# A change to a kernel

A Trainium2 kernel in raw Bass. Each change is traced through the code before it is run; then its result is given, and at the end why.

## The inputs

From the reference program:

~~~python
D_MODEL = 1024
BATCH = 1
SEQ = 1024
DEPTH = 1
CHUNK = 64
WINDOW = 128
WIN_CHUNKS = WINDOW // CHUNK
HEAD_DIM = 64
N_Q_HEADS = 8
N_KV_HEADS = 2
GQA_GROUP = N_Q_HEADS // N_KV_HEADS
ATTN_WIDTH = N_Q_HEADS * HEAD_DIM
KV_WIDTH = N_KV_HEADS * HEAD_DIM
ROPE_THETA = 10000.0
SSM_WIDTH = D_MODEL // 2
SSM_GROUP = 16
SSM_GROUPS = SSM_WIDTH // SSM_GROUP
SSM_STATE = 64
DT_MIN = 0.001
DT_MAX = 0.1
MEM_LEN = 256
X_HEADS = 4
X_HEAD_DIM = 128
X_WIDTH = X_HEADS * X_HEAD_DIM
N_BRANCH = 3
D_FF = 4 * D_MODEL
EPS = 1e-6
NEG_INF = -1e30
_IN_SIZES = [ATTN_WIDTH, KV_WIDTH, KV_WIDTH, SSM_WIDTH, X_WIDTH, N_BRANCH * D_MODEL]
_IN_SPLITS = [int(v) for v in np.cumsum(_IN_SIZES)[:-1]]
IN_COLS = int(sum(_IN_SIZES))
kernel_name = 'chunk_causal_hybrid_swa_s5_memxattn_block'
~~~

The reference program's inputs, by name, type and shape:

~~~text
x: float32 [1, 1024, 1024]
mem: float32 [1, 256, 1024]
positions: int32 [1, 1024]
g_mix_pre: float32 [1, 1024]
g_mix_post: float32 [1, 1024]
g_mem: float32 [1, 1024]
g_mlp_pre: float32 [1, 1024]
g_mlp_post: float32 [1, 1024]
sinks: float32 [1, 8]
w_in: float32 [1, 1024, 4864]
w_mem_kv: float32 [1, 1024, 1024]
ssm_A_re: float32 [1, 32, 64]
ssm_A_im: float32 [1, 32, 64]
ssm_log_dt: float32 [1, 32]
ssm_B_re: float32 [1, 32, 64, 16]
ssm_B_im: float32 [1, 32, 64, 16]
ssm_C_re: float32 [1, 32, 16, 64]
ssm_C_im: float32 [1, 32, 16, 64]
ssm_D: float32 [1, 512]
w_glu: float32 [1, 512, 1024]
w_branch_attn: float32 [1, 512, 1024]
w_branch_ssm: float32 [1, 512, 1024]
w_branch_mem: float32 [1, 512, 1024]
w_out: float32 [1, 1024, 1024]
w_up: float32 [1, 1024, 4096]
w_down: float32 [1, 4096, 1024]
~~~

## The kernel

This version passes the check below. Parts that the changes do not touch are left out, as marked.

~~~python
from contextlib import ExitStack, contextmanager
import numpy as np
import concourse.bass as bass
from concourse import mybir
P = 128
D = 1024
L = 1024
KT = D // P
NT = L // P
MEM = 256
HD = 64
CH = 64
NCH = L // CH
# ... lines 14 to 18 left out
STEP = 8
NC8 = L // STEP
# ... lines 21 to 25 left out
UNIT = 2048
# ... lines 27 to 39 left out
RSQRT_SEED = float(0x5F3759DF)
MAGIC = 12582912.0
def _chunks_of(value, bits, n):
    out = []
    for _ in range(n - 1):
        e = int(np.floor(np.log2(abs(value))))
        c = float(np.floor(value / 2.0 ** (e - bits + 1)) * 2.0 ** (e - bits + 1))
        out.append(c)
        value -= c
    return out + [float(np.float32(value))]
TWO_PI = _chunks_of(2 * np.pi, 8, 4)
LN2 = _chunks_of(np.log(2.0), 12, 2)
PI_DOWN = float(np.float32(3.1415925))
# ... lines 53 to 64 left out
    if part < 2:
        return part if g == 0 else 2 + 3 * (g - 1) + part
    return 4 + 3 * g if g < 7 else 23
def spv_event(g, part):
    if part < 2:
# ... lines 70 to 75 stand in the diff
PAIR_EVENTS = [["uP2"] + DOWN_A, ["uP5", "uP3"] + DOWN_A, ["uP1", "uP6"] + DOWN_B, ["uP7", "uP4"] + DOWN_B]
def tile_of(t):
    return (t + 4) % 8
def gate_piece(gp):
    return gp // 16, gp % 16 // 2, gp % 2
def out_event(kind, t, e):
    if kind == "h" and t > 5:
        return FIRST["upA"] + 2 + 3 * (t - 6) + e
    return FIRST["out"] + 2 * OUT_ORDER.index(f"{kind}{t}") + e
# ... lines 85 to 88 left out
def hybrid_layer(nc, a, out):
    f32, f32r, i32 = mybir.dt.float32, mybir.dt.float32r, mybir.dt.int32
    ALU, ACT, AX = mybir.AluOpType, mybir.ActivationFunctionType, mybir.AxisListType
    add, sub, mul = ALU.add, ALU.subtract, ALU.mult
    ctx = ExitStack()
    with ctx:
        def sb(name, shape, dt=f32, stack=ctx):
            return stack.enter_context(nc.sbuf_tensor(name, shape, dt))
        def sem(name):
            return ctx.enter_context(nc.semaphore(name))
# ... lines 99 to 104 left out
        stat = sb("stat", [P, 8])
        rs = sb("rs", [P, 10])
        sumsq = sb("sumsq", [P, 40])
        mx = sb("mx", [P, 64])
# ... lines 109 to 116 left out
        raw = sb("raw", [P, 2, UNIT])
        whi = sb("whi", [P, 2, UNIT], f32r)
        wlo = sb("wlo", [P, 2, UNIT], f32r)
        hThi = sb("hThi", [P, KT, L], f32r)
        hTlo = sb("hTlo", [P, KT, L], f32r)
        tok = sb("tok", [P, 4096])
        yst = sb("yst", [P, 4, 512])
        yst2 = yst[:, 0:2, :]
        second = yst[:, 2:4, :].rearrange("p a b -> p (a b)")
# ... lines 126 to 132 left out
        with ExitStack() as att:
# ... lines 134 to 139 left out
            kT = sb("kT", [P, L], f32, att)
            vT = sb("vT", [P, L], f32, att)
            with overlay() as ov:
                memT = ov("memT", [P, KT, MEM])
                xst = ov("xst", [P, 5, D])
                hst = ov("hst", [P, 2, D])
                gpre = ov("gpre", [P, D])
                gmem = ov("gmem", [P, D])
                gload, gT, ones = gmem[0:KT, 0:P], gmem[:, P:P + KT], gmem[:, 2 * P:3 * P]
                diag, scale = gmem[:, 3 * P:5 * P], gmem[:, 5 * P:7 * P]
                junk = ov("junk", [P, D])
            with overlay() as ov:
# ... lines 152 to 156 left out
                with overlay() as ov2:
                    cosT = ov2("cosT", [P, L])
                    sinT = ov2("sinT", [P, L])
# ... lines 160 to 180 left out
        with overlay() as ov:
            yhi = ov("yhi", [P, BT, L], f32r)
            ylo = ov("ylo", [P, BT, L], f32r)
            acc = ov("acc", [P, KT, L])
# ... lines 185 to 189 left out
        xtile = lambda idx: xst[:, idx % 9, :] if idx % 9 < 5 else tok[:, (idx % 9 - 5) * D:(idx % 9 - 4) * D]
        def mem_w(s):
            halves = [kT[:, :], vT[:, :]] if s == 2 else                 [(raw[:, s, :] if s < 2 else yst[:, :, :].rearrange("p a b -> p (a b)"))[:, h * 1024:h * 1024 + 1024] for h in range(2)]
            return [v.rearrange("p (k c) -> p k c", k=KT // 2) for v in halves]
        qwin = tok[:, :].rearrange("p (a n h c) -> p a h n c", a=2, n=NCH, h=2)
        qflat = tok[:, :].rearrange("p (a n x) -> p a n x", a=2, n=NCH)
        uc = tok[:, :].rearrange("p (g i c) -> p g i c", g=32, i=STEP)
        gl = [t[:, :, :, :].rearrange("p a b c -> p (a b) c") for t in (E, v5, z5, xs)]
        craw = z5[:, :, :, :].rearrange("p a r (d x) -> p a r d x", d=2)
# ... lines 199 to 205 stand in the diff
        bank_full = [sem(f"bank_full{b}") for b in range(8)]
        bank_free = [sem(f"bank_free{b}") for b in range(8)]
        w_loaded = [sem(f"w_loaded{s}") for s in range(2)]
        mem_w_in = [sem(f"mem_w_in{s}") for s in range(4)]
# ... lines 210 to 238 left out
        x_back, x1_made, x1_sent, h2_made = [sem("x_back0"), sem("x_back1")], sem("x1_made"), sem("x1_sent"), sem("h2_made")
# ... lines 240 to 246 left out
        pair_full = [sem(f"pair_full{k}") for k in range(4)]
        pair_free = [sem(f"pair_free{k}") for k in range(4)]
        turn_in = [sem(f"turn_in{h}") for h in range(2)]
        kept_in = [sem(f"kept_in{h}") for h in range(2)]
# ... lines 251 to 258 stand in the diff
        def wait_free(eng, n, it=0, per=0):
            if n >= 8:
                eng.wait_ge(bank_free[n % 8], n // 8 + it * (per // 8))
        def wait_full(eng, n, it=0, per=0):
            eng.wait_ge(bank_full[n % 8], n // 8 + 1 + it * (per // 8))
        def wait_taken(eng, n, it=0, per=0):
            eng.wait_ge(bank_free[n % 8], n // 8 + 1 + it * (per // 8))
        def parts(u):
            if u in (U_OUT + 2, U_OUT + 3):
                h = slice(2 * (u - U_OUT - 2), 2 * (u - U_OUT - 2) + 2)
                return [y[:, h, :].rearrange("p a b -> p (a b)") for y in (yhi, ylo)]
            return [w[:, u % 2, :] for w in (whi, wlo)]
        def prep_hi(act, u, n_before, it=0, per=0, ev=0):
# ... lines 272 to 275 left out
            nc.scalar.activation(parts(u)[0], raw[:, u % 2, :], ACT.Copy).then_inc(w_hi, 1)
        def prep_lo(dve, u, it=0, per=0):
            hi, lo = parts(u)
            dve.wait_ge(w_hi, u + 1 - U_QX + it * per)
            nc.vector.tensor_tensor(lo, raw[:, u % 2, :], hi.bitcast(f32), sub).then_inc(w_lo, 1)
# ... lines 281 to 287 left out
        h_dram = nc.dram_tensor("h_scratch", (5, 2, P, 4, 512), f32r, kind="Internal").ap()
        S_T1, S_T2, S_T4, S_B11, S_T3 = range(5)
        f_quad = {"A11": tok[:, 0:1024].rearrange("p (c t) -> p c t", c=2), "A12": tok[:, 1024:2048].rearrange("p (c t) -> p c t", c=2),
                  "A21": yst[:, 0:2, :], "A22": yst[:, 2:4, :]}
        f_quad.update(S1=scr[:, :, :], S2=f_quad["A21"], S3=f_quad["A11"], S4=f_quad["A12"])
        common = tok[:, 2048:4096].rearrange("p (t c) -> p t c", t=4)
        def raw_half(slot, k):
            return raw[:, slot, 1024 * k:1024 * k + 1024]
# ... lines 296 to 321 left out
        tok_part = [tok[:, 1024 * i:1024 * i + 1024].rearrange("p (k t) -> p k t", k=2) for i in range(4)]
# ... lines 323 to 326 left out
        def step_sum(i):
            which, half = STEPS[i]
            return tok_part[{S_T3: half, S_T2: half, S_T1: 2, S_T4: 3}[which]]
        def step_space(eng, i):
            if i > 0:
# ... lines 332 to 337 stand in the diff
                if u in (U_QX, U_QX + 1):
                    wait_full(sp, mem_event(u - U_QX, 1))
                elif u > U_QX:
                    sp.wait_ge(w_lo, u - 1 - U_QX + it * per)
                for dst, src in pieces:
                    sp.dma_start(dst, src).then_inc(w_loaded[u % 2], 16)
            def cols(u, src, kt=KT):
                v = raw[:, u % 2, :].rearrange("p (k c) -> p k c", k=kt)
# ... lines 346 to 348 left out
            for idx in range(2):
                sp.dma_start(xst[:, idx, :], a["mem"][0][idx * P:(idx + 1) * P, :]).then_inc(mem_in[idx], 16)
            w_in, x = a["w_in"][0], a["x"][0].rearrange("(c i) d -> i c d", i=STEP)
            def x_tile(idx):
                if idx == 9:
                    wait_full(sp, norm_event(0, 1))
                    sp.wait_ge(square_sum, 1)
                sp.dma_start(xtile(idx), x[idx - 2]).then_inc(tile_in[idx % 9], 16)
            for s in range(4):
                src = a["w_mem_kv"][0][:, s * 256:(s + 1) * 256].rearrange("(k p) c -> p k c", p=P)
                for h, v in enumerate(mem_w(s)):
                    sp.dma_start(v, src[:, 4 * h:4 * h + 4, :]).then_inc(mem_w_in[s], 16)
                for idx in (2 * s + 2, 2 * s + 3):
                    x_tile(idx)
                if s == 0:
                    sp.dma_start(gpre[:, :], a["g_mix_pre"][0].partition_broadcast(P)).then_inc(gain2_in, 16)
            for s in range(2):
                load(U_QX + s, cols(U_QX + s, w_in[:, C_QX + s * 256:C_QX + (s + 1) * 256]))
            for s in range(2):
                u = U_Q + s
                v = raw[:, u % 2, :].rearrange("p (k i j c) -> p k i j c", k=KT, i=2, j=2)
# ... lines 370 to 376 left out
            def kernel_matrix(r):
                for g in range(2):
                    wait_taken(sp, FIRST[f"s5m{r}"] + g)
                for pr in range(RP):
                    sp.dma_start(k_dram[r, pr].rearrange("g c x -> c g x"), kst[32 * pr + SG:32 * pr + 2 * SG, :, :]).then_inc(k_stored, 16)
                if r:
                    for e in range(2):
                        wait_full(sp, FIRST[f"s5y{r - 1}"] + e)
                sp.wait_ge(k_stored, 16 * RP * (r + 1))
                src = k_dram[r].rearrange("q g c x -> c (q g) x")
                for j in range(STEP):
                    sp.dma_start(Mt[SG * j:SG * j + SG, :, SG * j:P], src[:, :, 0:P - SG * j]).then_inc(k_loaded, 16)
# ... lines 389 to 392 left out
            for s in range(2):
                u = U_MERGE_A + s
                v = raw[:, u % 2, :].rearrange("p (k c) -> p k c", k=BT)
                load(u, [(v[64 * j:64 * j + 64, :, :], a["w_branch_attn"][0][256 * j:256 * j + 256, s * 512:s * 512 + 512]
                          .rearrange("(k p) c -> p k c", p=HD)) for j in range(2)])
            for s in range(2):
                u = U_GLU + s
                v = raw[:, u % 2, :].rearrange("p (k h c) -> p k h c", k=BT, h=2)
# ... lines 401 to 405 left out
            for s, c in enumerate((1, 0, 2, 3)):
                load(U_OUT + s, cols(U_OUT + s, a["w_out"][0][:, c * 256:(c + 1) * 256]))
            up, down = a["w_up"][0], a["w_down"][0]
            def unit_load(slot, pieces, count):
                sp.wait_ge(w_lo, count)
                for dst, source in pieces:
                    sp.dma_start(dst, source).then_inc(w_loaded[slot], 16)
# ... lines 413 to 416 left out
            for s, pieces in enumerate((up_unit(0, 0), up_unit(1, 0), down_unit(0, 0), down_unit(1, 0), up_unit(0, 1), up_unit(1, 1))):
# ... lines 418 to 422 left out
                unit_load(UP0, units[0], w_count(5, m))
                unit_load(UP1, units[1], w_count(6, m))
                if not last:
                    unit_load(UP1, units[3], w_count(11, m))
                    unit_load(UP0, units[2], w_count(13, m))
# ... lines 428 to 444 stand in the diff
            g.memset(ident[:, :], 0.0).then_inc(consts, 1)
            g.memset(halfpi[:, :], float(np.float32(np.pi / 2))).then_inc(consts, 1)
            pool.wait_ge(consts, 2)
            g.affine_select(out=ident[:, :], in_=ident[:, :], compare_op=ALU.not_equal, fill=1.0, base=0,
# ... lines 449 to 451 left out
            x = a["x"][0].rearrange("(c i) d -> i c d", i=STEP)
            pool.wait_ge(tile_in[7], 16)
            for k, name in enumerate(("ssm_A_re", "ssm_A_im")):
# ... lines 455 to 459 left out
            g.dma_start(stat[:, 7:8], a["inv_freq"]).then_inc(pos_in, 16)
# ... lines 461 to 477 left out
            for k, name in enumerate(("ssm_B_re", "ssm_B_im")):
                g.dma_start(sB[:, k, :, :], a[name][0].rearrange("(k g) p c -> (g p) k c", g=2)).then_inc(s5_in, 16)
            for k, name in enumerate(("ssm_C_re", "ssm_C_im")):
# ... lines 481 to 492 left out
            def y_piece(pc):
# ... lines 494 to 496 left out
                g.dma_start(yst[:, k, :], y_dram[b, k, :, half * 512:half * 512 + 512]).then_inc(y_loaded[k], 16)
            def gate_back(i):
# ... lines 499 to 501 left out
                g.dma_start(tok[:, (i % 4) * L:(i % 4 + 1) * L], g_dram[b, i % 8]).then_inc(gate_in[i % 4], 16)
# ... lines 503 to 528 left out
            yx = yst[:, :, :].rearrange("p (s a) c -> p s (a c)", s=2)
            def x_load(t):
                g.dma_start(yx[:, t % 2, :], x[t]).then_inc(x_back[t % 2], 16)
            pool.wait_ge(y_lo, 24)
            x_load(0)
            x_load(1)
            pool.wait_ge(merged, 42)
            g.dma_start(tok[:, 0:D], a["g_mix_post"][0].partition_broadcast(P)).then_inc(post_gains, 16)
            pool.wait_ge(merged, 44)
# ... lines 538 to 544 stand in the diff
                    x_load(t + 2)
            g.memset(acc[:, :, :], 0.0).then_inc(acc_zero, 1)
            pool.wait_ge(h2_made, NT)
            for e in range(2):
                wait_taken(pool, out_event("h", 7, e))
            def h_back(which, k, dsts, landed):
                for hl, dst in enumerate(dsts):
# ... lines 552 to 560 left out
            for k in range(2):
                for hl, y in enumerate((hThi, hTlo)):
                    g.dma_start(h_dram[S_B11, hl, :, 2 * k:2 * k + 2, :], h_quarter(y, 0, 0)[:, 2 * k:2 * k + 2, :]).then_inc(turn_in[k], 16)
            for i, (which, half) in enumerate(STEPS):
# ... lines 565 to 583 left out
                for k in range(2):
                    h_back(S_T2, k, kept2, kept_in)
            for m in range(6):
                streams(m, False)
            streams(6, True)
# ... lines 589 to 604 stand in the diff
            def copy_out(n, dst, src=None):
                wait_full(act, n)
                A.activation(dst, banks[n % 8][:, :] if src is None else src, ACT.Copy).then_inc(bank_free[n % 8], 1)
            def square(idx):
                if idx < 2:
# ... lines 610 to 615 left out
            def norm_hi(idx):
                for e in range(2):
                    n = norm_event(idx, e)
                    wait_full(act, n)
                    A.activation(hThi[:, 4 * e:4 * e + 4, (idx - 2) * P:(idx - 1) * P],
                                 banks[n % 8][:, :].rearrange("p (k t) -> p k t", k=4), ACT.Copy).then_inc(split_hi, 1)
            def memory(s, i):
                n = mem_event(s, i)
                wait_full(act, n)
                A.activation(vm[:, i, (s - 2) * 256:(s - 1) * 256], banks[n % 8][:, 0:256], ACT.Copy, scale=rs[:, i:i + 1])\
                    .then_inc(bank_free[n % 8], 1)
            tokq = tok[:, :].rearrange("p (i t) -> p i t", i=4)
            A.dma_start(gload, a["g_mem"][0].rearrange("(k p) -> k p", p=P)).then_inc(gains_in, 16)
            for idx in range(6):
                if idx == 4:
                    copy_out(SCALE_EVENT, scale, banks[SCALE_EVENT][:, 0:256])
# ... lines 632 to 647 left out
            A.activation(sload[:, 2, :].rearrange("k (g p) -> k g p", g=2), ldt[:, :].unsqueeze(2).to_broadcast([NPAIR, 2, ST]),
                         ACT.Copy).then_inc(s5_dt, 1)
            for s in range(2):
# ... lines 651 to 655 left out
                if s == 0:
# ... lines 657 to 660 left out
                    A.activation(cosT[:, :], cosT[:, :], ACT.Sin, scale=-1.0, bias=halfpi[:, 0:1]).then_inc(trig_done, 1)
                    for m in range(4):
                        rows = slice(32 * m, 32 * m + 32)
                        ins = A.activation(sinT[rows, :], sinT[rows, :], ACT.Sin, scale=1.0 if m % 2 else -1.0)
                    ins.then_inc(trig_done, 1)
            act.wait_ge(s5_trig, 1)
            A.activation(small[:, 5, :], small[:, 5, :], ACT.Sin, scale=-1.0, bias=halfpi[:, 0:1]).then_inc(s5_trig_done, 1)
            A.activation(small[:, 4, :], small[:, 4, :], ACT.Sin).then_inc(s5_trig_done, 1)
            for i, e in enumerate(X_ORDER):
                wait_taken(act, FIRST["xsc"] + i)
                A.activation(prob[:, e, :], prob[:, e, :], ACT.Exp).then_inc(x_exp, 1)
            A.activation(vm_hi[:, :, :], vm[:, :, :], ACT.Copy).then_inc(vm_high, 1)
            def turn(i):
# ... lines 674 to 681 left out
                for m in range(4):
                    to, at = slice(32 * m, 32 * m + 32), slice(32 * (m ^ 1), 32 * (m ^ 1) + 32)
                    ins = A.activation(dst[to], src[at], ACT.Copy)
                ins.then_inc(turned, 1)
            for s in range(2):
                n0 = FIRST["q"] + 4 * s
                prep_hi(act, U_Q + s + 1, n0 - 1)
                for i in range(2):
                    for half in range(2):
                        n = n0 + 2 * i + half
                        copy_out(n, qwin[:, s, i, :, :].rearrange("p n (c j) -> p j n c", j=STEP)[:, 4 * half:4 * half + 4, :, :],
# ... lines 693 to 698 left out
            for half in range(2):
                n = n0 + half
                copy_out(n, kT[:, :].rearrange("p (c j) -> p j c", j=STEP)[:, 4 * half:4 * half + 4, :],
# ... lines 702 to 706 left out
            def p_hi_of(q):
                for m in range(2):
                    n = FIRST["xpv"] + pv_event(q, m)
                    wait_full(act, n)
                    A.activation(pT_hi[:, q % 2, m, :], banks[n % 8][:, :], ACT.Copy).then_inc(p_high, 1)
# ... lines 712 to 748 left out
            for i in range(STEP):
# ... lines 750 to 757 left out
            for ri in range(2):
# ... lines 759 to 761 left out
                A.activation(cpk[0:64, ri, :, :], src[0:64, 0, :, :], ACT.Copy)
                A.activation(cpk[64:P, ri, :, :], src[64:P, 1, :, :], ACT.Copy).then_inc(bank_free[n % 8], 1)
# ... lines 764 to 775 left out
            def y_piece(pc, hi):
                half, k = pc % 8 // 4, pc % 4
                act.wait_ge(y_loaded[k], 16 * (pc // 4 + 1))
                if pc < 8:
                    A.activation(hi[:, k, :].rearrange("p (j c) -> p c j", j=STEP)[:, 64 * half:64 * half + 64, :],
                                 yst[:, k, :].rearrange("p (c j) -> p c j", j=STEP), ACT.Copy).then_inc(y_hi, 1)
                else:
                    A.activation(hi[:, k, half * 512:half * 512 + 512], yst[:, k, :], ACT.Copy).then_inc(y_hi, 1)
# ... lines 784 to 795 left out
            for e in range(8):
# ... lines 797 to 799 left out
                A.activation(dst, banks[n % 8][:, :].rearrange("p (i c) -> p i c", i=4), ACT.Copy).then_inc(split_hi, 1)
# ... lines 801 to 806 left out
            for s in range(2):
                n0 = FIRST["glu"] + 8 * s
                prep_hi(act, U_GLU + s + 1, n0 - 1)
                for j in range(4):
# ... lines 811 to 814 left out
                    A.activation(yhi[:, 2 * s + j // 2, (j % 2) * 512:(j % 2) * 512 + 512], yst[:, j, :], ACT.Copy).then_inc(y_hi, 1)
            for s in range(2):
                prep_hi(act, U_MERGE_M + s + 1, FIRST["mergeM"] + 8 * s - 1)
            for s in range(2):
                prep_hi(act, U_MERGE_S + s + 1, FIRST["mergeS"] + 8 * s - 1)
                for k in range(4 * s, 4 * s + 4):
# ... lines 821 to 825 left out
                    A.activation(hThi[:, k, :], acc[:, k, :], ACT.Copy).then_inc(m_hi, 1)
            A.activation(parts(U_OUT + 1)[0][:, 1024:UNIT], raw[:, (U_OUT + 1) % 2, 1024:UNIT], ACT.Copy).then_inc(w_hi, 1)
            for s in range(2, 4):
                prep_hi(act, U_OUT + s, FIRST["out"] - 1)
            yx = yst[:, :, :].rearrange("p (s a) c -> p s (a c)", s=2)
            flat = scr[:, :, :].rearrange("p a c -> p (a c)")
            squares = {"o": 0, "x": 0}
            def square2(kind, src, column):
# ... lines 834 to 837 left out
                squares[kind] += 1
                A.activation(flat, src, ACT.Square, accum_out=sumsq[:, column:column + 1]).then_inc(sq_o if kind == "o" else sq_x, 1)
            def square_o(t):
                square2("o", acc[:, t, :], 10 + t)
            def h2_hi(t):
                for e in range(2):
                    n = out_event("h", t, e)
                    wait_full(act, n)
                    A.activation(hThi[:, 4 * e:4 * e + 4, t * P:(t + 1) * P],
                                 banks[n % 8][:, :].rearrange("p (k t) -> p k t", k=4), ACT.Copy).then_inc(split_hi, 1)
            def square_x(t):
                act.wait_ge(x1_made, t + 1)
                square2("x", yx[:, t % 2, :], 18 + t)
            for step in OUT_ORDER[:-2]:
# ... lines 852 to 863 left out
                else:
                    h2_hi(t)
                    if t == 5:
                        square_x(NT - 1)
            def step_high(i):
# ... lines 869 to 872 left out
                A.activation(staged(i)[0], step_sum(i), ACT.Copy).then_inc(step_hi, 1)
            def plain_mlp():
                for pc, (s, c, h) in enumerate(UP_FIRST):
# ... lines 876 to 880 left out
                    if pc == 0:
                        act.wait_ge(sq_o, NT)
                        act.wait_ge(sq_x, NT)
# ... lines 884 to 886 left out
                    A.activation(yhi[:, 2 * s + c, h * 512:h * 512 + 512], yst[:, pc % 4, :], ACT.Copy).then_inc(f_hi, 1)
# ... lines 888 to 892 left out
            def w_hi_of(j, m):
                source, place = W_PARTS[j]
                A.activation(w_slot(whi, place), source, ACT.Copy).then_inc(w_hi, 1)
            def f_hi_of(name, q):
                A.activation(y_place(yhi, q), f_quad[name], ACT.Copy).then_inc(f_hi, 1)
            def take(name, m, dst):
                pair_ready(act, name, m)
                A.activation(dst, pair_banks(pair_of(name, 1)), ACT.Copy).then_inc(pair_free[pair_of(name, 1)], 1)
            def diff(count, m):
                act.wait_ge(diffs_made, count + 8 * m)
            def sums(count, m):
                act.wait_ge(sums_made, count + 4 * m)
            def squares(count, m):
                act.wait_ge(f_sq, 8 + count + 2 * m)
# ... lines 907 to 911 left out
            def up_phase(m, last):
# ... lines 913 to 925 left out
                if last:
# ... lines 927 to 930 left out
                    A.activation(whi[:, UP0, 0:1024], raw_half(UP0, 0), ACT.Copy).then_inc(w_hi, 1)
                    pair_ready(act, "uP3", m)
                    A.activation(whi[:, UP0, 1024:2048], raw_half(UP0, 1), ACT.Copy).then_inc(w_hi, 1)
# ... lines 934 to 937 left out
                    A.activation(whi[:, UP1, :], raw[:, UP1, :], ACT.Copy).then_inc(w_hi, 1)
# ... lines 939 to 989 left out
            for i, (t, s) in enumerate(LAST_DOWN):
                wait_taken(act, n_last + i)
                if i < 2:
                    act.wait_ge(sq_o, NT)
                    act.wait_ge(sq_x, NT)
                else:
                    act.wait_ge(sq_f, i - 1)
# ... lines 997 to 1002 stand in the diff
            issued = [0]
            def mark(ins):
                issued[0] += 1
                ins.then_inc(chain, 1)
            def settle():
                dve.wait_ge(chain, issued[0])
            def do(ins):
                mark(ins)
                settle()
            def rstd(src):
                mark(V.tensor_scalar(stat[:, 0:1], src, 1.0 / D, EPS, mul, add))
                mark(V.tensor_scalar(stat[:, 3:4], src, -0.5 / D, -0.5 * EPS, mul, add))
                settle()
                do(V.tensor_scalar(stat[:, 1:2].bitcast(i32), stat[:, 0:1].bitcast(i32), -0.5, RSQRT_SEED, mul, add))
                for _ in range(3):
                    do(V.scalar_tensor_tensor(out=stat[:, 2:3], in0=stat[:, 1:2], scalar=stat[:, 3:4], in1=stat[:, 1:2], op0=mul, op1=mul))
                    do(V.scalar_tensor_tensor(out=stat[:, 1:2], in0=stat[:, 2:3], scalar=1.5, in1=stat[:, 1:2], op0=add, op1=mul))
            def reduce_angle(x, k):
                do(V.tensor_scalar(k, x, float(np.float32(1 / (2 * np.pi))), MAGIC, mul, add))
# ... lines 1022 to 1026 left out
            def cmul(o, x, y, t):
                mark(V.tensor_tensor(t[0], x[0], y[0], mul))
                mark(V.tensor_tensor(t[1], x[1], y[1], mul))
                mark(V.tensor_tensor(t[2], x[0], y[1], mul))
                mark(V.tensor_tensor(t[3], x[1], y[0], mul))
                settle()
                mark(V.tensor_tensor(o[0], t[0], t[1], sub))
                mark(V.tensor_tensor(o[1], t[2], t[3], add))
                settle()
            def rstd2(pair):
                c = slice(2 * pair, 2 * pair + 2)
                y, v, nv, t = rs[:, c], stat[:, 0:2], stat[:, 2:4], stat[:, 4:6]
                dve.wait_ge(square_sum, 2 * pair + 2)
                mark(V.tensor_scalar(v, sumsq[:, c], 1.0 / D, EPS, mul, add))
                mark(V.tensor_scalar(nv, sumsq[:, c], -0.5 / D, -0.5 * EPS, mul, add))
                settle()
                do(V.tensor_scalar(y.bitcast(i32), v.bitcast(i32), -0.5, RSQRT_SEED, mul, add))
                for _ in range(3):
                    do(V.tensor_tensor(t, y, y, mul))
                    do(V.tensor_tensor(t, t, nv, mul))
                    do(V.scalar_tensor_tensor(out=y, in0=t, scalar=1.5, in1=y, op0=add, op1=mul))
            def norm_h(idx):
# ... lines 1049 to 1053 left out
                V.scalar_tensor_tensor(out=hst[:, idx % 2, :], in0=xtile(idx), scalar=rs[:, idx:idx + 1],
                                       in1=gpre[:, :], op0=mul, op1=mul).then_inc(h_made, 1)
            def norm_lo(idx):
                for e in range(2):
                    n = norm_event(idx, e)
                    sl = (slice(None), slice(4 * e, 4 * e + 4), slice((idx - 2) * P, (idx - 1) * P))
# ... lines 1060 to 1062 left out
            def scaled_keys(s, i):
                n = mem_event(s, i)
                wait_full(dve, n)
                V.tensor_tensor(kmT[:, 2 * s + i, :], banks[n % 8][:, 0:256], scale, mul).then_inc(bank_free[n % 8], 1)
# ... lines 1067 to 1077 left out
            for i in range(2):
                V.tensor_scalar(diag[:, i * P:(i + 1) * P], ident[:, :], rs[:, i:i + 1], None, mul).then_inc(diag_made, 1)
# ... lines 1080 to 1099 left out
            do(V.tensor_scalar(sinT[:, :], yst2[:, :, :].rearrange("p a b -> p (a b)").bitcast(i32), stat[:, 7:8], None, mul))
            reduce_angle(sinT[:, :], cosT[:, :])
            dve.sem_inc(trig_arg, 1)
            sm = [small[:, k, :] for k in range(12)]
            def exp_exact(o, x, t):
                k, r, pw = t
                do(V.tensor_scalar(r, x, 200.0, -200.0, ALU.min, ALU.max))
                do(V.tensor_scalar(k, r, float(np.float32(1 / np.log(2.0))), MAGIC, mul, add))
# ... lines 1108 to 1125 left out
            dve.sem_inc(s5_trig, 1)
            exp_exact(sm[6], sm[6], sm[1:4])
            prep_lo(dve, U_QX + 2)
            XS = float(P) ** -0.5
            for i, e in enumerate(X_ORDER):
# ... lines 1131 to 1133 left out
                m2 = mx[:, 2 * e:2 * e + 2]
# ... lines 1135 to 1153 left out
            def rope(i):
                e = ROPE[i]
                half = slice((e % 2) * 512, (e % 2) * 512 + 512)
# ... lines 1157 to 1159 left out
                mark(V.tensor_tensor(scr[:, i % 2, :], scr[:, i % 2, :], sinT[:, half], mul))
                mark(V.tensor_tensor(qk, qk, by_chunk(cosT[:, half]), mul))
# ... lines 1162 to 1167 left out
            for i in range(2, 7):
                rope(i)
                if i > 4:
                    n = FIRST["kv"] + i - 3
                    wait_full(dve, n)
                    V.tensor_copy(vT[:, :].rearrange("p (c j) -> p j c", j=STEP)[:, 4 * i - 20:4 * i - 16, :],
# ... lines 1174 to 1183 left out
            for e in range(16):
# ... lines 1185 to 1201 left out
                for lo, hi, nk in parts:
                    ins = V.scalar_tensor_tensor(out=pe4[:, lo:hi, 0:nk], in0=ps[:, lo:hi, 0:nk], scalar=SS,
# ... lines 1204 to 1207 left out
            def s_normalise(e):
# ... lines 1209 to 1216 left out
                for lo, hi, nk in parts:
                    ins = V.tensor_tensor(pe4[:, lo:hi, 0:nk], pe4[:, lo:hi, 0:nk],
# ... lines 1219 to 1282 left out
            def make_x(r):
# ... lines 1284 to 1287 left out
                dve.sem_inc(s5_x, 1)
# ... lines 1289 to 1291 left out
            for r in range(4):
# ... lines 1293 to 1307 left out
                dve.sem_inc(s5_ca, 1)
# ... lines 1309 to 1318 left out
                for e in range(2):
# ... lines 1320 to 1329 left out
                    dve.sem_inc(bank_free[n % 8], 1)
# ... lines 1331 to 1340 left out
                dve.sem_inc(s5_xs, 1)
# ... lines 1342 to 1353 left out
            def y_piece(pc, hi, lo):
                half, k = pc % 8 // 4, pc % 4
                dve.wait_ge(y_hi, pc + 1)
                if pc < 8:
                    h, l = (y[:, k, :].rearrange("p (j c) -> p c j", j=STEP)[:, 64 * half:64 * half + 64, :] for y in (hi, lo))
                    V.tensor_tensor(l, yst[:, k, :].rearrange("p (c j) -> p c j", j=STEP), h.bitcast(f32), sub).then_inc(y_lo, 1)
                else:
                    h = slice(half * 512, half * 512 + 512)
                    V.tensor_tensor(lo[:, k, h], yst[:, k, :], hi[:, k, h].bitcast(f32), sub).then_inc(y_lo, 1)
# ... lines 1363 to 1369 left out
            for s in range(2):
                prep_lo(dve, U_MERGE_A + s + 1)
                for j in range(8):
# ... lines 1373 to 1379 left out
                    dve.sem_inc(bank_free[n % 8], 1)
                    if s:
                        y_piece(8 + j, hThi[:, 4:8, :], hTlo[:, 4:8, :])
            for s in range(2):
                prep_lo(dve, U_GLU + s + 1)
                for j in range(4):
# ... lines 1386 to 1389 left out
                    V.tensor_tensor(yst[:, j, :], banks[n % 8][:, :], scr[:, j % 2, :], mul).then_inc(bank_free[n % 8], 1)
                    dve.wait_ge(y_hi, 16 + 4 * s + j + 1)
                    V.tensor_tensor(ylo[:, 2 * s + j // 2, h], yst[:, j, :], yhi[:, 2 * s + j // 2, h].bitcast(f32), sub).then_inc(y_lo, 1)
# ... lines 1393 to 1413 left out
            yx = yst[:, :, :].rearrange("p (s a) c -> p s (a c)", s=2)
# ... lines 1415 to 1424 left out
            def h2(t):
# ... lines 1426 to 1430 left out
                V.scalar_tensor_tensor(out=tok[:, (2 + t % 2) * D:(3 + t % 2) * D], in0=yx[:, t % 2, :], scalar=stat[:, 1:2],
                                       in1=tok[:, D:2 * D], op0=mul, op1=mul).then_inc(h2_made, 1)
# ... lines 1433 to 1453 left out
            dve.wait_ge(x1_sent, 16 * NT)
# ... lines 1455 to 1478 left out
            def plain_mlp():
                for pc, (s, c, hf) in enumerate(UP_FIRST):
                    n, ct, h = up_event(pc, True), 2 * s + c, slice(hf * 512, hf * 512 + 512)
# ... lines 1482 to 1486 left out
                    V.tensor_tensor(yst[:, pc % 4, :], scr[:, pc % 2, :], scr[:, pc % 2, :], mul).then_inc(f_sq, 1)
                    dve.wait_ge(f_hi, pc + 1)
                    V.tensor_tensor(ylo[:, ct, h], yst[:, pc % 4, :], yhi[:, ct, h].bitcast(f32), sub).then_inc(f_lo, 1)
# ... lines 1490 to 1494 left out
                for s in range(2):
                    for t in range(NT):
                        n = F + 8 + 8 * s + t
                        h = slice(s * 512, s * 512 + 512)
# ... lines 1499 to 1505 left out
                        if s and t in (2, 4, 6, 7):
                            for b in range(2):
                                wait_taken(dve, F + 16 + (t - 1 + b if t < 7 else 7 * b))
                            dve.sem_inc(pair_free[{2: 1, 4: 2, 6: 3, 7: 0}[t]], 1)
# ... lines 1510 to 1518 left out
            def f_lo_of(name, q, count, m):
                dve.wait_ge(f_hi, 8 + count + 7 * m)
                V.tensor_tensor(y_place(ylo, q), f_quad[name], y_place(yhi, q).bitcast(f32), sub).then_inc(f_lo, 1)
            def w_diff(dst, x, y, count, m):
                if count > 1:
                    dve.wait_ge(diffs_made, count - 1 + 8 * m)
                V.tensor_tensor(dst, x, y, sub if count != 2 else add).then_inc(diffs_made, 1)
# ... lines 1526 to 1556 left out
            def up_phase(m, last):
# ... lines 1558 to 1576 left out
                if last:
# ... lines 1578 to 1589 left out
                    V.tensor_tensor(wlo[:, UP1, :], raw[:, UP1, :], whi[:, UP1, :].bitcast(f32), sub).then_inc(w_lo, 1)
# ... lines 1591 to 1644 left out
                w_diff(raw_half(UP0, 0), raw_half(UP0, 0), raw_half(UP1, 0), 1, m + 1)
                add_pair("dP4", 0, c21, m)
                next_second(m + 1, lambda: add_pair("dP4", 1, c21, m))
            plain_mlp()
            with dve.Fori(0, 6) as m:
# ... lines 1650 to 1659 stand in the diff
                do(V.tensor_scalar(y.bitcast(i32), v.bitcast(i32), -0.5, RSQRT_SEED, mul, add))
                for _ in range(3):
                    if n == 1:
                        do(V.scalar_tensor_tensor(out=w, in0=y, scalar=nv, in1=y, op0=mul, op1=mul))
                    else:
# ... lines 1665 to 1676 stand in the diff
                n, h = n_last + i, slice(s * 512, s * 512 + 512)
                wait_full(dve, n)
# ... lines 1679 to 1693 stand in the diff
            def product(dst, lhs, rhs, kt, start=True, stop=True, ready=None):
                for k in range(kt):
                    if ready:
                        ready(k)
                    for i, (p, q) in enumerate(((0, 0), (0, 1), (1, 0))):
# ... lines 1699 to 1703 left out
            def transposes(n, srcs, dsts=None, by=ident[:, :]):
                wait_free(pe, n)
                for i, src in enumerate(srcs):
# ... lines 1707 to 1713 left out
            half = lambda h: slice(h * 512, h * 512 + 512)
# ... lines 1715 to 1722 left out
            def memory(s, i):
                pe.wait_ge(mem_w_in[s], 32)
                n = mem_event(s, i)
                w, c = mem_w(s), slice(i * P, i * P + P)
# ... lines 1727 to 1776 left out
            tokq = tok[:, :].rearrange("p (i t) -> p i t", i=4)
# ... lines 1778 to 1804 left out
            for q in range(8):
# ... lines 1806 to 1814 left out
                c = slice(h * P, h * P + P)
# ... lines 1816 to 1819 left out
            def window_scores(first):
                for e in range(first, first + 8, 2):
                    for j in range(2):
                        wait_free(pe, score_event(e + j))
                    for sl in range(4):
                        ch, pair = e + sl // 2, sl % 2
                        k0, nk = (0, 64) if ch == 0 else (64 * (ch - 1), P)
                        for j in range(2):
                            rows = slice(64 * j, 64 * j + 64)
                            ins = T.matmul(banks[score_event(e + j) % 8][:, sl * P:sl * P + nk], qflat[rows, pair, ch, :],
                                           kT[rows, k0:k0 + nk], start=True, stop=True)
# ... lines 1831 to 1842 left out
            hs = [h[:, :, :].rearrange("p k (i c) -> p k i c", i=STEP) for h in (hThi, hTlo)]
            for s in range(2):
# ... lines 1845 to 1847 left out
                for i in range(STEP):
# ... lines 1849 to 1888 left out
            for r in range(4):
# ... lines 1890 to 1925 left out
                pe.wait_ge(k_loaded, 16 * STEP * (r + 1))
# ... lines 1927 to 1974 left out
            for e, s, number in ((0, 1, 0), (0, 0, 1), (1, 0, 2), (1, 1, 3)):
                unit(U_OUT + number)
                w = kept if e else ring
                if number == 0:
                    for t in range(2):
                        wait_free(pe, out_event("w", t, e))
                    for k in range(KT):
                        pe.wait_ge(m_lo, k + 1)
                        for t in range(2):
                            rows = slice(t * P, t * P + P)
# ... lines 1985 to 2068 left out
            def down_phase(m):
                for p, (name, q, parts_made, place) in enumerate(DOWN_PRODUCTS):
# ... lines 2071 to 2074 left out
                    for t in range(4):
# ... lines 2076 to 2078 left out
                        rows, opens = slice(t * P, t * P + P), name not in ("dP6", "dP3", "dP4")
# ... lines 2080 to 2126 left out
~~~

## The check

Each version is built for the chip and then run in the instruction-level simulator with its race detector on. The run must end, and the outputs must be finite and agree with the reference within bounds. A version can fail by a data race, a semaphore race, a deadlock, NaN or inf, wrong values, a read of memory that it has not written, or a refusal by the build. The simulator fills memory that was never written with NaN and refuses most reads of bytes that still belong to an earlier tile.

## Change 1, to the kernel above

~~~diff
--- before.py
+++ after.py
@@ -70,6 +70,9 @@
         return (2 * g if g < 4 else 10 + 2 * (g - 4) if g < 6 else 16 + 2 * (g - 6)) + part
     return (8, 9, 14, 15, 20, 21, 22, 23)[g]
 LAST_DOWN = [(0, 0), (1, 0), (2, 0), (0, 1), (1, 1), (2, 1)] + [(t, s) for t in range(3, 8) for s in range(2)]
+ROOTS = [(0, 1), (2, 3), (4, 5), (6,)]
+ROOT_AFTER = {4: 0, 7: 1, 11: 2, 13: 3}
+SCALE_AFTER = {5: (0, 1), 8: (2, 3), 12: (4, 5), 14: (6,)}
 UP_PRODUCTS = [("uP1", 0, 0), ("uP2", 1, 1), ("uP6", 3, 2), ("uP5", 2, 3), ("uP7", 4, 0), ("uP3", 5, 1), ("uP4", 6, 2)]
 DOWN_PRODUCTS = [("dP1", 0, 1, 3), ("dP5", 2, 2, 0), ("dP6", 3, 3, 1), ("dP3", 0, 5, 2), ("dP7", 2, 6, 0), ("dP2", 1, 4, 1), ("dP4", 0, 7, 2)]
 DOWN_A, DOWN_B = ["dP1", "dP6", "dP7", "dP4"], ["dP5", "dP3", "dP2"]
@@ -199,7 +202,7 @@
         sload = scr[0:NPAIR, 0, 0:384].rearrange("p (a x) -> p a x", a=3)
         y_dram = nc.dram_tensor("y_scratch", (2, BT, P, L), f32, kind="Internal").ap()
         g_dram = nc.dram_tensor("gate_scratch", (3, KT, P, L), f32, kind="Internal").ap()
-        x1_dram = nc.dram_tensor("x1_scratch", (L, D), f32, kind="Internal").ap()
+        x1_dram = nc.dram_tensor("x1_scratch", (P, D), f32, kind="Internal").ap()
         k_dram = nc.dram_tensor("kernel_scratch", (4, RP, 2, SG, P), f32, kind="Internal").ap()
         psum = ctx.enter_context(nc.psum_tensor("bank", [P, 8, 512], f32))
         banks = [psum[:, b, :] for b in range(8)]
@@ -251,8 +254,9 @@
         third_in = [sem(f"third_in{h}") for h in range(2)]
         turn_used = sem("turn_used")
         step_made, step_hi, step_lo, step_out = sem("step_made"), sem("step_hi"), sem("step_lo"), [sem(f"step_out{k}") for k in range(2)]
-        x1_back = [sem(f"x1_back{s}") for s in range(3)]
-        out_made, out_sent = sem("out_made"), [sem(f"out_sent{s}") for s in range(3)]
+        root_made, rows_scaled = sem("root_made"), sem("rows_scaled")
+        x1_back = sem("x1_back")
+        out_made, out_added, out_sent = sem("out_made"), [sem(f"out_added{s}") for s in range(3)], sem("out_sent")
         chain = sem("chain")
         diag_made = sem("diag_made")
         block = ctx.enter_context(nc.Block())
@@ -332,6 +336,12 @@
                 eng.wait_ge(step_out[i % 2 if i > 1 else 0], 32 * max(i // 2, 1))
         def loaded(slot, u, it):
             return w_loaded[slot], 16 * (2 * ((u - U_QX) // 2 + 1) + 2) + it * 64
+        def roots(k):
+            return [mx[:, 8 * k + 2 * j:8 * k + 2 * j + len(ROOTS[k])] for j in range(4)]
+        def last_rows(t):
+            return yst[:, 2 * (t % 2):2 * (t % 2) + 2, :].rearrange("p a c -> p (a c)") if t < 2 or t > 5 else \
+                raw[:, (t - 2) // 2, (t % 2) * D:(t % 2) * D + D]
+        out_rows = out[0].rearrange("(c i) d -> i c d", i=STEP)
         @block.sync
         def _(sp):
             def load(u, pieces, it=0, per=0):
@@ -428,17 +438,12 @@
             for m in range(6):
                 mlp(m, False)
             mlp(6, True)
-            rows = out[0].rearrange("(c i) d -> i c d", i=STEP)
-            for t in range(NT):
-                sp.wait_ge(out_made, t + 1)
-                if t < NT - 1:
-                    sp.dma_start(rows[tile_of(t)], tok[:, (1 + t % 3) * D:(2 + t % 3) * D]).then_inc(out_sent[t % 3], 16)
-            c = (1 + (NT - 1) % 3) * D
-            sp.dma_start(rows[tile_of(NT - 1), :, 0:512], tok[:, c:c + 512]).then_inc(out_sent[1], 16)
-            sp.wait_ge(out_made, NT + 1)
-            sp.dma_start(rows[tile_of(NT - 1), :, 512:D], tok[:, c + 512:c + D]).then_inc(out_sent[1], 16)
-            for s, count in enumerate((3, 4, 2)):
-                sp.wait_ge(out_sent[s], 16 * count)
+            for h in range(2):
+                sp.wait_ge(out_made, h + 1)
+                sp.dma_start(out_rows[tile_of(NT - 1), :, h * 512:h * 512 + 512], tok[:, D + h * 512:D + h * 512 + 512]).then_inc(out_sent, 16)
+            sp.wait_ge(out_sent, 32)
+            for s, count in enumerate((2, 2, 3)):
+                sp.wait_ge(out_added[s], 16 * count)
         @block.gpsimd
         def _(pool):
             g = nc.gpsimd
@@ -538,7 +543,7 @@
             g.dma_start(tok[:, D:2 * D], a["g_mlp_pre"][0].partition_broadcast(P)).then_inc(post_gains, 16)
             for t in range(NT):
                 pool.wait_ge(x1_made, t + 1)
-                g.dma_start(x1_dram[t * P:(t + 1) * P, :], yx[:, t % 2, :]).then_inc(x1_sent, 16)
+                g.dma_start(x1_dram if t == tile_of(NT - 1) else out_rows[t], yx[:, t % 2, :]).then_inc(x1_sent, 16)
                 if t + 2 < NT:
                     pool.wait_ge(x1_sent, 16 * (t + 1))
                     pool.wait_ge(h2_made, t + 1)
@@ -589,16 +594,12 @@
             pool.wait_ge(x1_sent, 16 * NT)
             pool.wait_ge(f_lo, 8 + 42 + 1)
             g.dma_start(tok[:, 0:D], a["g_mlp_post"][0].partition_broadcast(P)).then_inc(last_gain, 16)
-            def x1_load(t):
-                g.dma_start(tok[:, (1 + t % 3) * D:(2 + t % 3) * D], x1_dram[tile_of(t) * P:(tile_of(t) + 1) * P, :]).then_inc(x1_back[t % 3], 16)
             pool.wait_ge(joined, 3)
-            x1_load(1)
-            x1_load(2)
             pool.wait_ge(f_lo, 8 + 42 + 4)
-            x1_load(0)
-            for t in range(3, NT):
-                pool.wait_ge(out_sent[t % 3], 16 * (t // 3))
-                x1_load(t)
+            g.dma_start(tok[:, D:2 * D], x1_dram).then_inc(x1_back, 16)
+            for t in range(NT - 1):
+                pool.wait_ge(rows_scaled, t + 1)
+                g.dma_start(out_rows[tile_of(t)], last_rows(t), accum_op=add).then_inc(out_added[t if t < 2 else 2 if t < 5 else t - 5], 16)
         @block.scalar
         def _(act):
             A = nc.scalar
@@ -997,6 +998,10 @@
                 column = (26 if s == 0 else 10) + t
                 A.activation(scr[:, i % 2, :], acc[:, tile_of(t), s * 512:s * 512 + 512], ACT.Square,
                              accum_out=sumsq[:, column:column + 1]).then_inc(sq_f, 1)
+                for done in SCALE_AFTER.get(i, ()):
+                    k = done // 2
+                    act.wait_ge(root_made, k + 1)
+                    A.activation(last_rows(done), last_rows(done), ACT.Copy, scale=roots(k)[2][:, done % 2:done % 2 + 1]).then_inc(rows_scaled, 1)
         @block.vector
         def _(dve):
             V = nc.vector
@@ -1650,10 +1655,9 @@
                 up_phase(m, False)
                 down_phase(m)
             up_phase(6, True)
-            def finish(tiles):
+            def root(tiles, places):
                 c, n = slice(tiles[0], tiles[-1] + 1), len(tiles)
-                v, nv, y, w = (stat[:, 2 * k:2 * k + n] for k in (0, 1, 2, 3)) if n == 1 else \
-                    (stat[:, 0:2], stat[:, 2:4], rs[:, 0:2], stat[:, 4:6])
+                v, nv, y, w = places
                 dve.wait_ge(sq_f, LAST_DOWN.index((tiles[-1], 1)) + 1)
                 do(V.scalar_tensor_tensor(out=v, in0=sumsq[:, 26:34][:, c], scalar=D * EPS, in1=sumsq[:, 10:18][:, c], op0=add, op1=add))
                 mark(V.tensor_scalar(nv, v, -0.5, None, mul))
@@ -1665,12 +1669,7 @@
                         do(V.tensor_tensor(w, y, y, mul))
                         do(V.tensor_tensor(w, w, nv, mul))
                     do(V.scalar_tensor_tensor(out=y, in0=w, scalar=1.5, in1=y, op0=add, op1=mul))
-                for k, t in enumerate(tiles):
-                    xt = tok[:, (1 + t % 3) * D:(2 + t % 3) * D]
-                    dve.wait_ge(x1_back[t % 3], 16 * (t // 3 + 1))
-                    for h in ([slice(0, D)] if t < NT - 1 else [slice(0, 512), slice(512, D)]):
-                        V.scalar_tensor_tensor(out=xt[:, h], in0=yx[:, t % 2, h], scalar=y[:, k:k + 1], in1=xt[:, h], op0=mul, op1=add)\
-                            .then_inc(out_made, 1)
+                return y
             dve.wait_ge(last_gain, 16)
             n_last = F + 24
             for i, (t, s) in enumerate(LAST_DOWN):
@@ -1679,15 +1678,18 @@
                 a = acc[:, tile_of(t), :]
                 V.tensor_tensor(a[:, h], banks[n % 8][:, :], a[:, h], add).then_inc(bank_free[n % 8], 1)
                 wait_taken(dve, n)
-                if (t, s) == (2, 0):
-                    continue
-                h = slice(0, D) if t == 2 else h
-                mark(V.scalar_tensor_tensor(out=yx[:, t % 2, h], in0=a[:, h], scalar=float(D) ** 0.5, in1=tok[:, h],
-                                            op0=mul, op1=mul))
-                if s == 1 and t in (1, 3, 5):
-                    finish((t - 1, t))
-                elif s == 1 and t > 5:
-                    finish((t,))
+                if t > 5 and s == 0:
+                    dve.wait_ge(out_added[t - 6], 16)
+                mark(V.scalar_tensor_tensor(out=last_rows(t)[:, h], in0=a[:, h], scalar=float(D) ** 0.5, in1=tok[:, h], op0=mul, op1=mul))
+                if i in ROOT_AFTER:
+                    root(ROOTS[ROOT_AFTER[i]], roots(ROOT_AFTER[i]))
+                    dve.sem_inc(root_made, 1)
+            y7 = root((NT - 1,), [stat[:, k:k + 1] for k in range(4)])
+            dve.wait_ge(x1_back, 16)
+            for h in range(2):
+                c = slice(h * 512, h * 512 + 512)
+                V.scalar_tensor_tensor(out=tok[:, D + c.start:D + c.stop], in0=last_rows(NT - 1)[:, c], scalar=y7,
+                                       in1=tok[:, D + c.start:D + c.stop], op0=mul, op1=add).then_inc(out_made, 1)
         @block.tensor
         def _(pe):
             T = nc.tensor
~~~

### Trace

1. The hunks, in order.
- Tables `ROOTS`, `ROOT_AFTER`, `SCALE_AFTER`.
- `x1_dram` shrinks to (P, D).
- `x1_back`/`out_sent` become single semaphores; `root_made`, `rows_scaled` and three `out_added` are new.
- Helpers: `roots(k)` (columns of `mx`), `last_rows(t)` (slices of `yst` and `raw`) and `out_rows`.
- SP sends only the last tile in two halves, then waits for `out_sent` and `out_added`.
- Pool writes x1 straight to `out_rows[t]`, except one tile; later it issues seven accumulating DMAs.
- ACT scales finished rows in place.
- DVE: `finish` becomes `root`, and the final add remains only for tile 7.

2. Tables. `LAST_DOWN` is 0:(0,0) 1:(1,0) 2:(2,0) 3:(0,1) 4:(1,1) 5:(2,1) 6:(3,0) 7:(3,1) 8:(4,0) 9:(4,1) 10:(5,0) 11:(5,1) 12:(6,0) 13:(6,1) 14:(7,0) 15:(7,1). `ROOT_AFTER` keys 4, 7, 11, 13 are exactly where tiles (0,1), (2,3), (4,5), (6) finish. `roots(3)` ends at column 31 of the 64 in `mx`, and `done % 2` for tile 6 is 0, its only column.

3. Does the exempted tile match? `tile_of(7)` = 11 % 8 = 3, so t=3 goes to `x1_dram`, and SP writes `out_rows[tile_of(NT - 1)]` = row set 3. The accumulates use `tile_of(0..6)` = 4,5,6,7,0,1,2, each already holding x1. They match.

4. Can an accumulate run before its x1 has landed? The Trainium skill's DMA page warns that an accumulate reads the destination and writes later with nothing holding it. Pool has `pool.wait_ge(x1_sent, 16 * NT)` before the accumulates, which is the full count of all eight stores; the `x1_dram` reload sits behind it too. Each row set is accumulated once. Accumulating DMAs belong to the GpSimd queue, where these are; both sides are fp32 here.

5. Is `tok[:, D:2 * D]` free for the reload? The old `x1_load(0)` wrote those bytes behind the same `f_lo, 8 + 42 + 4` wait, and that wait remains.

6. Is `raw` free for tiles 2 to 5? The printed loads in the last pass are consumed by ACT's `whi` copies and DVE's `wlo` subtractions. DVE's lo halves need ACT's hi halves, and they stand in `up_phase(6, True)`, before the loop. The first new write is at i=2, after `wait_full`. Parts of `up_phase` are left out; nothing printed still reads `raw` there.

7. ACT's scaling of tiles 0 and 1. DVE's i=4 trip marks the last `last_rows` write, then `root` waits `sq_f` ≥ 5 and settles every `chain` mark before `dve.sem_inc(root_made, 1)`. ACT reaches `root_made` ≥ 1 after square 5. ACT supplied `sq_f` = 5 at i=4 without any scaling wait, so no cycle arises. At 7/8, 11/12 and 13/14 the same order holds. The scale operand is a `[P,1]` AP with Copy, a form already used with `rs[:, i:i+1]`.

8. `rows_scaled` is raised by ACT only, in order 0..6, and ACT is FIFO, so ≥ t+1 means tile t is scaled when pool issues its DMA.

9. `out_added` mapping `t if t < 2 else 2 if t < 5 else t - 5`: t=0→0, 1→1, 2,3,4→2, 5→0, 6→1. Totals are 2, 2, 3, which equal SP's `(2, 2, 3)`; SP's final waits are for full counts.

10. DVE has intermediate waits: at t=6, s=0 (i=12) `out_added[0]` ≥ 16, meant for tile 0's DMA, since `last_rows(6)` reuses the yst half of tile 0. Tile 5's DMA raises the same semaphore. Can it be issued before that wait has passed?
- DVE i=12: `V.tensor_tensor(...).then_inc(bank_free[n % 8], 1)`, then `wait_taken`, then the `out_added[0]` wait.
- ACT i=12: `wait_taken(act, n_last + 12)` is met by that very `bank_free` increment, which precedes the `out_added` wait. Its square runs; `root_made` ≥ 3 was met at DVE i=11; tiles 4 and 5 are scaled and `rows_scaled` becomes 6.
- Pool: `rows_scaled` ≥ 6 lets tile 5's DMA go. Pool never waits for `out_added`.
So nothing orders tile 5's increments after DVE's wait, nor after tile 0's completion.

11. Could queue order close it? Both DMAs leave the same Pool queue, yet the Trainium skill's DMA page says that two DMAs in flight on one semaphore can mix: early engine completions of the later one fill the count of the earlier. Sixteen can be reached by partial increments of tile 0 plus some of tile 5. The wait then proves nothing, and DVE may overwrite the yst half that tile 0's DMA still reads.

12. Tile 6 with `out_added[1]`: DVE waits ≥ 16 at i=14 for tile 1. ACT scales tile 6 after square 14, released by DVE's i=14 `bank_free` increment, again before the wait; `root_made` ≥ 4 came at i=13. The same gap appears a second time.

13. In likely timing tile 0's DMA ends many steps earlier, since it is issued around i=5. The values would then be right; only ordering is missing. `out_added[2]` has no intermediate wait and is clean.

14. The tail: `root((7,), stat 0..3)` settles the tile 7 writes, `x1_back` ≥ 16 covers the reload, and `out_made` 1 and 2 release SP's two halves in DVE order. `out_sent` ≥ 32 is the total of both. No fault appears.

15. Weighing. Data flow, tile numbers, counts and progress hold. The standing fault is the reuse of `out_added[0]` and `out_added[1]` by tiles 5 and 6 while DVE's waits for 16 are still open. A detector that looks at ordering should report a wait that different increments can meet. A buffer race on yst would follow only from that. The forecast is a semaphore race; a pass is possible if the detector treats same-queue DMA increments as ordered, or judges only by actual timing.

Verdict before the run: it fails with a semaphore race (chance of passing: 36 in 100).

### Result

The version failed with a semaphore race.

~~~text
SemaphoreRace: Pool (I-842) increments semaphore 230:out_added0 from 16 to 32 and is not ordered after DVE (I-4869)'s wait for it >= 16, which can be met by Pool (I-832) (incremented it to 16) and also by this update: on hardware the wait may pass after either.
~~~

## Trying a fix

Step 10 found it: I-832 is tile 0's accumulate, I-842 tile 5's, both raising out_added0, and I-4869 is DVE's wait at i=12; step 12 has out_added[1]'s twin. Each waited semaphore needs one DMA only; out_added[2], read only at its total, can take tiles 5 and 6.

~~~diff
--- before.py
+++ after.py
@@ -443,5 +443,5 @@
                 sp.dma_start(out_rows[tile_of(NT - 1), :, h * 512:h * 512 + 512], tok[:, D + h * 512:D + h * 512 + 512]).then_inc(out_sent, 16)
             sp.wait_ge(out_sent, 32)
-            for s, count in enumerate((2, 2, 3)):
+            for s, count in enumerate((1, 1, 5)):
                 sp.wait_ge(out_added[s], 16 * count)
         @block.gpsimd
@@ -600,5 +600,5 @@
             for t in range(NT - 1):
                 pool.wait_ge(rows_scaled, t + 1)
-                g.dma_start(out_rows[tile_of(t)], last_rows(t), accum_op=add).then_inc(out_added[t if t < 2 else 2 if t < 5 else t - 5], 16)
+                g.dma_start(out_rows[tile_of(t)], last_rows(t), accum_op=add).then_inc(out_added[min(t, 2)], 16)
         @block.scalar
         def _(act):
~~~

`out_added[0]` and `out_added[1]` now each get 16 from a single DMA, so DVE's two waits have one source each. `out_added[2]` gets tiles 2 to 6, 80 in all, and only SP waits on it, for exactly 16 * 5. No semaphore or buffer is added. The remaining risk is a fault beyond the stopping point, in the final halves or in the reuse of `raw`, `mx` or `stat` beside left-out lines. A pass is likely. Chance of passing: 86 in 100.

The patched version passed the check.

The run confirms the patch in the simulator; the patched version was not run on a chip. It cures the fault at both places, adds no wait and gives up no overlap; the `out_added[1]` half was not tested alone. "Each waited semaphore needs one DMA only" is too strong: SP waits on `out_added[2]`, which five DMAs raise, and a later increment ordered after the wait is also safe.

## Why change 1 failed

When DMAs share a semaphore, an increment that a wait did not count must be ordered after that wait or after the increments it counted. Before the change, `x1_load(t)` waited for `out_sent`, which followed DVE's wait on `x1_back`.

On a chip harm is possible, not run: the DMA page says that a later DMA's early engine completions can fill an earlier one's count, so DVE could overwrite bytes still being read. Tile 0's long head start makes it improbable.

The trace in hindsight. Step 10 decided it, by following tile 5's DMA back to a `bank_free` increment that DVE makes before its wait. Steps 2 and 9 hold on a recount: the `LAST_DOWN` positions, the index map and the totals 2, 2, 3.

Step 12's second place was not reported, likely since the run stopped at the first; the patched version has neither. Step 13's timing is a guess.

Step 6 rested partly on left-out lines of `up_phase`; the patched version keeps that reuse of `raw` and meets no report in the simulator.

To carry over. When several DMAs share a semaphore and one consumer waits for an intermediate count, check that every later DMA on it is issued only after that wait has passed, or after the increments that it counts have landed; issue order on one queue and a correct final total do not settle it.
